# A change to a kernel

A Trainium2 kernel in raw Bass. Each change is traced through the code before it is run; then its result is given, and at the end why.

## The inputs

From the reference program:

~~~python
D_MODEL = 1024
BATCH = 1
SEQ = 512
DEPTH = 1
HEAD_DIM = 64
BLOCK = 128
RMS_EPS = 1e-6
SUBLN_EPS = 1e-5
A_HEADS = 4
A_QK = A_HEADS * 2 * HEAD_DIM
A_WIDTH = A_HEADS * 2 * HEAD_DIM
B_HEADS = 8
B_KV_HEADS = 2
B_GROUP = B_HEADS // B_KV_HEADS
B_WIDTH = B_HEADS * HEAD_DIM
B_KV = B_KV_HEADS * HEAD_DIM
WINDOW = 128
C_HEADS = 8
C_WIDTH = C_HEADS * HEAD_DIM
N_BRANCH = 3
SPLITS = (A_QK, A_QK, A_WIDTH, A_WIDTH,
          B_WIDTH, B_KV, B_KV, B_WIDTH,
          C_WIDTH, C_WIDTH, C_WIDTH, C_HEADS, C_WIDTH,
          N_BRANCH * D_MODEL)
D_IN = sum(SPLITS)
D_MIX = D_MODEL
RG_WIDTH = 3 * D_MIX // 8
HG_WIDTH = 3 * D_MIX // 8
SC_WIDTH = D_MIX - RG_WIDTH - HG_WIDTH
RG_HEADS = RG_WIDTH // HEAD_DIM
HG_HEADS = HG_WIDTH // HEAD_DIM
RG_CONV = 4
SC_CONV = 3
FFN_CONV = 3
RG_C = 8.0
HG_CHUNK = 64
D_FF = 2816
PLE_DIM = 256
EPS = 1e-6
N_PROJ = sum(PROJ_SIZES)
PROJ_SPLITS = [int(s) for s in np.cumsum(PROJ_SIZES)[:-1]]
_drawn_inputs = setup_inputs
def setup_inputs(seed=0):
    out = dict(first_inputs(seed))
    for name, value in second_inputs(seed + 1).items():
        if name != "x":
            out[name + "_2"] = value
    return out
def setup_inputs(seed=0):
    import zlib
    import numpy as np
    out = dict(_drawn_inputs(seed))
    spreads = {}
    factors = {'b_forget': 4.293,
     'lambda_k1': 5.141,
     'lambda_q2': 5.392,
     'subln_gain': 3.149,
     'sinks': 5.693,
     'rg_b_r_2': 23.66,
     'rg_b_i_2': 8.0,
     'mix_out_gain_2': 4.162,
     'norm_ffn_gain_2': 4.993,
     'final_norm_gain_2': 8.078}
    for name, (base, spread) in spreads.items():
        noise = np.random.default_rng([zlib.crc32(name.encode()), seed]).standard_normal(out[name].shape)
        drawn = base * np.exp(spread * noise) if base else spread * noise
        out[name] = __import__('jax').numpy.asarray(drawn.astype(out[name].dtype))
    for name, factor in factors.items():
        out[name] = (out[name] * factor).astype(out[name].dtype)
    return out
~~~

## The kernel

This version passes the check below. Parts that the changes do not touch are left out, as marked.

~~~python
import math
from contextlib import ExitStack
import numpy as np
import concourse.bass as bass
from concourse import mybir
F32 = mybir.dt.float32
F32R = mybir.dt.float32r
U8 = mybir.dt.uint8
ALU = mybir.AluOpType
ACT = mybir.ActivationFunctionType
P = 128
T = 512
H = T // 2
KD = 8
BLK = 4
NEG = -1.0e30
LOWEST = -3.0e38
LEVELS = [8, 16, 32]
# ... lines 19 to 25 stand in the diff
LAM_INIT = 0.8 - 0.6 * math.exp(-0.3 * 0)
QA, KA, VA, GA, QB, KB, VB, GB, QC, KC, VC, FC, GC, GM = (
    0, 512, 1024, 1536, 2048, 2560, 2688, 2816, 3328, 3840, 4352, 4864, 4872, 5384)
AU, AG, BQ, BF, BV, BG, CB, CC, CV = 0, 384, 768, 1152, 1536, 1920, 2304, 2560, 2816
COLUMN = {"qA": QA, "kA": KA, "gateA": GA, "qB": QB, "kB": KB, "vBt": VB, "gateB": GB, "qC": QC, "gateC": GC,
          "au": AU, "ag": AG, "bq": BQ, "bf": BF, "bg": BG, "cb": CB, "cc": CC, "cv": CV}
VEC = {}
def _vec_table():
    at = 0
# ... lines 35 to 42 left out
def plan_units():
    units = []
    def fm(name, col, width=P, nk=KD):
        units.append([(name, k, col, width) for k in range(nk)])
    def tm(name, col, nb):
        for k in range(KD):
            units.append([(name, k, col + P * e, P) for e in range(nb)])
# ... lines 50 to 52 left out
    for k in range(KD):
        units.append([("win", k, VC + P * e, P) for e in range(4)] + [("win", k, FC, 8)])
# ... lines 55 to 72 left out
    for d in range(8):
# ... lines 74 to 76 left out
        units.append([(n, k, P * d, P) for n in ("up_c", "up_a") for k in range(4)])
        units.append([("up_b", k, P * d, P) for k in range(4)])
    for d in range(2):
        fm("wo", P * d, nk=7)
    units.append([("wo", 7, P * d, P) for d in range(2)])
    for d in range(2, 8):
        fm("wo", P * d)
    for c in (BF, BQ):
# ... lines 85 to 97 stand in the diff
        fm("ffn_up", 2816 + P * j)
    for d in range(8):
        for k in range(0, NPAIR, 8):
            units.append([("ffn_dn", kk, P * d, P) for kk in range(k, min(k + 8, NPAIR))])
    units.append([("ple_p", k, P * d, P) for d in range(4) for k in range(2)])
    units.append([("ple_p", k, P * d, P) for d in range(4, 8) for k in range(2)])
# ... lines 104 to 111 left out
class Plan:
    def __init__(self):
# ... lines 114 to 122 left out
        self.bank, self.before, self.holder, self.turn = {}, {}, {}, {}
        self.split_next = 0
        self.held, self.kept, self.clock, self.score_banks = {}, {}, 0, (4, 5, 6)
        self.slot_of, self.slot_user, self.slot_before, self.slots = {}, {}, {}, 0
        self.background, self.heads, self.gates, self.ticks = [], [], [], 0
        self.stages()
# ... lines 129 to 139 stand in the diff
        self.turn[ring] = n + 1
        self.hold(banks[n % len(banks)], tile)
    def take_any(self, tile, keep=False):
        bank = min((b for b in range(8) if b not in self.kept), key=lambda b: self.held.get(b, -1))
# ... lines 144 to 150 left out
    def hold(self, bank, tile):
        self.bank[tile] = bank
        self.before[tile] = self.holder.get(bank)
# ... lines 154 to 156 left out
    def split_to(self, last):
        while self.split_next <= min(last, len(self.units) - 1):
            self.add("split", self.split_next)
            self.split_next += 1
    def enter(self, mat, k, col):
        u, _, begins, _ = self.where[mat, k, col]
        if begins:
            self.split_to(u + LOOK)
    def proj(self, tile, mat, col, ks=range(KD), start=True, stop=True, between=None):
        for i, k in enumerate(ks):
            self.enter(mat, k, col)
            self.add("proj", tile, mat, col, k, start and i == 0, stop and i == len(ks) - 1, i == len(ks) - 1)
            if between:
                between(i)
    def tile(self, ring, tile, mat="win", between=None):
        self.take(ring, tile)
        self.proj(tile, mat, COLUMN[tile[0]] + P * tile[1], between=between)
# ... lines 174 to 180 stand in the diff
        while gens:
            try:
                next(gens[0])
# ... lines 184 to 186 left out
    def tick(self, i=None):
        if i in (1, 5, None):
            self.advance(self.gates)
        if i in (3, 7, None):
            self.advance(self.heads)
    def pipeline(self, groups):
        n, kind = len(groups), groups[0][0][0]
        for g in groups[0:2]:
            for u in g:
# ... lines 196 to 204 stand in the diff
                        self.take("S", ("scores", *u, m))
                if kind != "A":
# ... lines 207 to 215 stand in the diff
                if j == 0:
                    self.take("Y", y)
                self.add("values", kind, h, j)
                if j == 3 and kind != "A":
# ... lines 220 to 234 stand in the diff
        together = [units] if len(units) * wd <= T else [[u] for u in units]
        for us in together:
            slot = self.slots % (4 if kind == "C" else 3)
            self.slots += 1
            for n, u in enumerate(us):
                self.slot_of[u] = slot, n * wd
            self.slot_before[us[0]] = self.slot_user.get(slot)
            self.slot_user[slot] = us[-1]
            self.take("S", ("turn", *us[0]))
            self.add("turn", *us)
    def stages(self):
        add, take = self.add, self.take
# ... lines 247 to 252 left out
        for m in range(4):
            take("main", ("kC", m))
# ... lines 255 to 257 left out
        take("S", ("norm1",))
# ... lines 259 to 261 left out
        self.tile("S", ("qC", 0))
        take("S", ("columns1",))
# ... lines 264 to 266 left out
        self.tile("S", ("qC", 1))
        add("out", "qC", 1)
        for m in range(4):
            take("main", ("vC", m))
        take("Y", ("vF", 0))
        for m in range(1, 4):
            take("S", ("vF", m))
# ... lines 274 to 285 stand in the diff
        self.tile("main", ("qC", 2), between=sums)
        add("out", "qC", 2)
        self.tile("main", ("qC", 3))
        add("out", "qC", 3)
        take("S", ("cq",))
        add("cq")
# ... lines 292 to 301 stand in the diff
            take("main", ("vA", m))
        for k in range(KD):
            self.enter("win", k, VA)
            add("vA", k)
            self.step()
# ... lines 307 to 318 stand in the diff
                add("vB")
        self.background.append(self.pipeline(b))
# ... lines 321 to 330 stand in the diff
            gate("gateC", "yC", t)
        add("masks_in")
        for d in range(3):
            for j in range(3):
                gm(d, j)
# ... lines 336 to 339 left out
        while self.background:
            self.step()
        add("rg_const")
        for d in range(8):
            if d >= 3:
                for j in range(3):
                    gm(d, j)
            for n in "cab":
                take("main", ("up", n, d))
                self.proj(("up", n, d), "up_" + n, P * d, range(4))
# ... lines 350 to 352 left out
        for d in range(2):
            take("main", ("wo", d))
            self.proj(("wo", d), "wo", P * d, range(7), stop=False)
        for d in range(8):
            if d < 2:
                self.proj(("wo", d), "wo", P * d, [7], start=False)
            else:
                take("main", ("wo", d))
                self.proj(("wo", d), "wo", P * d)
            add("wo_out", d)
        self.second(add, take)
    def second(self, add, take):
        tick, take, release = self.tick, self.take_any, self.release
        def tile(name, t, between=None):
            take((name, t), keep=True)
            self.proj((name, t), "win2", COLUMN[name] + P * t, between=between)
        def tile_out(name, t, between=None):
            tile(name, t, between)
            add(name + "_out", t)
            release((name, t))
# ... lines 373 to 387 left out
        for t in range(3):
            tile("bq", t)
            if t == 0:
                take(("columns2",))
                add("columns2")
# ... lines 393 to 409 stand in the diff
            release(("bv", m))
        for t in range(3):
            tile_out("au", t, tick)
        self.gates.append(self.rg_steps())
        self.residuals = 0
        def residual():
            add("residual", self.residuals)
            self.residuals += 1
        for name in ("cc", "cv"):
            for t in range(2):
                tile_out(name, t, tick)
# ... lines 421 to 464 stand in the diff
            add("wout_out", d)
            release(("wout", d))
        add("begin3")
        for j in range(NPAIR):
            for half in range(2):
                take(("ffn", half, j))
                self.proj(("ffn", half, j), "ffn_up", 2816 * half + P * j)
# ... lines 472 to 477 left out
        for d in range(8):
            take(("down", d))
            self.proj(("down", d), "ffn_dn", P * d, range(NPAIR))
            add("down_out", d)
        for d in range(8):
            take(("pp", d))
            self.proj(("pp", d), "ple_p", P * d, range(2))
            add("pp_out", d)
        for d in range(6):
            take(("pg", d, 0))
            self.proj(("pg", d, 0), "ple_g", P * d)
# ... lines 489 to 508 left out
    def head_norms(self, groups):
        for i in range(len(groups) + 1):
            if i < len(groups):
                for k in groups[i]:
                    self.take_any(("head", k))
                    self.add("head_sums", k)
            for k in groups[i - 1] if i else ():
                if 3 <= k < 6:
                    self.add("head_scaled", k)
# ... lines 518 to 524 stand in the diff
        for h in (8, 16, 32, 64):
            for p in range(3):
                if p == 0 or h == 64 and p == 2:
                    for s in range(2):
                        take(("hg", h, s, p), keep=True)
                add("hg_scores", h, p)
                add("level", h, p)
# ... lines 532 to 536 left out
            yield
        for ps in ((0,), (1, 2)):
# ... lines 539 to 542 left out
            yield
        yield
# ... lines 545 to 547 left out
        yield
        for i in range(2):
            for s in range(2):
                take(("hg", 128, s, 2 * i))
            for p in (0, 1) if i == 0 else (2,):
                add("far_scores", 128, p)
                add("level", 128, p)
        yield
        add("far_values", 128, 0)
        add("far_values", 128, 1)
        for p in range(3):
# ... lines 559 to 562 left out
                add("far_values", 256, p - 1)
            yield
            if p == 0:
# ... lines 566 to 574 stand in the diff
            for g in range(2):
                self.take_any(("rg", t, g))
                add("rg_gate", t, g)
            yield
        for t in range(3):
            add("rg_decay", t)
            yield
        add("rg_root")
        for t in range(3):
            add("rg_scan", t)
            yield
class Ledger:
# ... lines 587 to 589 left out
    def up(self, name, *points, by=1):
        self.count[name] = self.count.get(name, 0) + by
        for p in points:
            self.made[p] = (name, self.count[name])
        return self.handles.get(name), by
    def at(self, *point):
        if self.points is None:
            return None, 1
        name, value = self.points.get(point, (None, 1))
        return self.handles.get(name), value
    def last(self, name):
        return self.handles.get(name), self.count[name]
class Engine:
    def __init__(self, do):
        self.do, self.passed = do, {}
    def wait_ge(self, handle, value):
        if handle is not None and self.passed.get(handle.name, 0) < value:
            self.passed[handle.name] = value
            self.do.wait_ge(handle, value)
# ... lines 609 to 614 left out
def build(nc, wall, xT, pT, vec, cst, cu8, rgw, out):
    plan = Plan()
    where, units, bank, before = plan.where, plan.units, plan.bank, plan.before
# ... lines 618 to 640 left out
    with ExitStack() as ctx:
# ... lines 642 to 656 left out
        def third(x, t):
            return x[:, T * t:T * t + T]
# ... lines 659 to 666 left out
        HH = ar("HH", KD * T, F32R)
        HL = ar("HL", KD * T, F32R)
# ... lines 669 to 684 left out
        hh = [HH[:, T * k:T * k + T] for k in range(KD)]
        hl = [HL[:, T * k:T * k + T] for k in range(KD)]
        a1 = Area(arena)
        qA, kA, vA, qC, kC, vC, qB = ([a1(f"{n}{t}", T)[:, :] for t in range(4)]
# ... lines 689 to 725 left out
        U3, A3, B3, G3 = (a2(n, 3 * T) for n in ("U3", "A3", "B3", "G3"))
# ... lines 727 to 794 left out
        def up(name, *points):
            return book.up(name, *points)
        def landing(name, *points):
            return book.up(name, *points, by=16)
        def at(*point):
            return book.at(*point)
# ... lines 801 to 806 left out
        def tensor(pe):
# ... lines 808 to 816 left out
            def proj(tile, mat, col, k, start, stop, ends):
                if tile[0] == "up":
                    n = tile[1].upper()
                    xh, xl, his, los = ([yhi[n, t] for t in range(4)], [ylo[n, t] for t in range(4)], "y_hi" + n,
                                        "y_lo" + n)
                else:
                    xh, xl, his, los = operands.get(tile[0], (hh, hl, "x_hi", "x_lo"))
                u, o, _, end = where[mat, k, col]
                hi, lo, b = whi[u % NS][:, o:o + P], wlo[u % NS][:, o:o + P], ps(*tile)
                if start:
                    free(tile)
                pe.wait_ge(*at("whi", u))
                pe.wait_ge(*at(his, k))
                pe.wait_ge(*at(los, k))
                pe.do.matmul(b, hi, xh[k], start=start, stop=False)
                pe.do.matmul(b, hi, xl[k], start=False, stop=False)
                pe.wait_ge(*at("wlo", u))
                m = pe.do.matmul(b, lo, xh[k], start=False, stop=stop)
                if end or ends:
                    m.then_inc(*up("proj", *[("used", u)] * end, *[("full", tile)] * ends))
            def kc_tiles(k):
                u = where["win", k, KC][0]
                for m in range(4):
# ... lines 840 to 849 left out
                    if m == 3 or k == KD - 1:
                        i.then_inc(*up("proj", ("full", ("kC", m)), ("used", u)))
# ... lines 852 to 863 left out
            def vc_tiles(k):
                u = where["win", k, VC][0]
                hi, lo = whi[u % NS], wlo[u % NS]
                for m in range(4):
# ... lines 868 to 879 left out
                    if m == 3 or k == KD - 1:
                        z.then_inc(*up("proj", ("full", ("vC", m)), ("used", u)))
            def token_tiles(name, col, nb, k, his, los):
                u = where["win2" if name == "bv" else "win", k, col][0]
                hi, lo = whi[u % NS][:, 0:nb * P], wlo[u % NS][:, 0:nb * P]
                for m in range(4):
# ... lines 886 to 896 left out
                    if m == 3 or k == KD - 1:
                        i.then_inc(*up("proj", ("full", (name, m)), ("used", u)))
# ... lines 899 to 912 left out
            def pair(one, two):
                kind, _, i = one
# ... lines 915 to 942 left out
            def turn(*units):
                tile = ("turn", *units[0])
                free(tile)
                for u in units:
                    p = Pr[soft[(*u, 0)] % 6]
                    o = plan.slot_of[u][1]
                    pe.wait_ge(*at("normal", u))
# ... lines 950 to 952 left out
            def values(kind, h, i):
# ... lines 954 to 960 left out
                for j in range(n):
                    for kd, hd, _ in us:
                        slot, at_col = plan.slot_of[kd, hd, i]
# ... lines 964 to 991 left out
            def rg_gate(t, g):
# ... lines 993 to 996 left out
                pe.do.matmul(ps("rg", t, g), RGW[:, c:c + P], third(U3, t), start=True, stop=True).then_inc(
# ... lines 998 to 1077 left out
            def head_sums(k):
                free(("head", k))
                pe.wait_ge(*at("head_square", k))
                sq = third(logs, k - 3) if 3 <= k < 6 else third(G3, k) if k < 3 else scc[k - 6]
                pe.do.matmul(ps("head", k), bdones, sq, start=True, stop=True).then_inc(
# ... lines 1083 to 1090 left out
            def half_tile(half, d):
# ... lines 1092 to 1094 left out
                for k in range(KD):
                    u, o, _, _ = where["ple_g", k, P * d]
# ... lines 1097 to 1104 left out
                z.then_inc(*up("proj", ("full", ("pg", d, half))))
# ... lines 1106 to 1116 left out
            follow({"proj": proj, "kC": kc_tiles, "norm1": first_sums,
                    "columns1": lambda: columns("columns1", rst, "rst"), "vC": vc_tiles,
                    "vA": lambda k: token_tiles("vA", VA, 4, k, "x_hi", "x_lo"),
                    "bv": lambda k: token_tiles("bv", BV, 3, k, "h2_hi", "h2_lo"),
                    "sums": forget_rows, "cq": forget_columns, "pair": pair, "scores": scores, "turn": turn, "values": values,
                    "late": late, "vB": turn_vb, "norms2": both_sums,
# ... lines 1123 to 1125 left out
                    "head_sums": head_sums, "norm3": ffn_sums, "half_tile": half_tile, "half_out": last_sums})
        def scalar(a):
            def tables(name):
                a.do.preload_act_table_set(name)
# ... lines 1130 to 1138 left out
            def first(k):
# ... lines 1140 to 1144 left out
                a.do.activation(sqs[(k - 1) % 2] if k else acc, xk[k], ACT.Square).then_inc(*up("a_norm", ("sq", k)))
# ... lines 1146 to 1148 left out
            def rsqrt(dst, src, bias, scale, *points, log=None):
                a.do.activation(dst, src, ACT.Ln, bias=bias, scale=scale).then_inc(*up("a_norm", *points))
                a.wait_ge(*last("a_norm"))
# ... lines 1152 to 1154 left out
            def norm1():
# ... lines 1156 to 1158 left out
                rsqrt(rst, ps("norm1"), eps6, 1.0 / 1024, ("empty", ("norm1",))).then_inc(*up("a_norm", ("rst",)))
            def x_norm(k):
                a.wait_ge(*at("x_normed", k))
                a.do.activation(hh[k], sqs[k % 2], ACT.Copy).then_inc(*up("xhi", ("x_hi", k)))
# ... lines 1163 to 1178 left out
            def out_tile(name, t):
# ... lines 1180 to 1187 left out
                if name[1] == "B" and name[0] != "v":
                    if name == "qB":
                        a.wait_ge(*at("neg_used", t + 4))
                    a.do.activation(head_h[name, t], ps(name, t), ACT.Copy,
                                    scale=0.125 if name == "qB" else 1.0).then_inc(*up("xhi", ("head_hi", name, t)))
# ... lines 1193 to 1220 left out
            def values(kind, h, i):
                if kind == "A" and i == 3:
# ... lines 1223 to 1225 left out
                    a.do.activation(Wr[h % 3], qA[h], ACT.Square).then_inc(*up("a_gate", ("ya_square", h)))
# ... lines 1227 to 1243 left out
            def gm_out(d, j):
                a.wait_ge(*at("full", ("gm", d, j)))
# ... lines 1246 to 1249 left out
                a.do.activation(GMs[(3 * d + j) % 9], ps("gm", d, j), ACT.Tanh, scale=0.5).then_inc(
# ... lines 1251 to 1265 left out
            def wo_out(d):
                a.wait_ge(*at("x_mixed", d))
                a.wait_ge(*at("gain2"))
                a.do.activation(hh[d], xk[d], ACT.Copy, scale=gain2[:, d:d + 1]).then_inc(*up("xhi", ("h2_hi", d)))
# ... lines 1270 to 1272 left out
                a.do.activation(o1, xk[d], ACT.Square).then_inc(*up("a_norm", ("sq1", d)))
                a.do.activation(o2, xk[d], ACT.Square, scale=vecs("final_gain", d)).then_inc(*up("a_norm", ("sq2", d)))
            def norms2():
                tables(LNEXP)
                a.wait_ge(*at("full", ("norm2a",)))
                rsqrt(r1, ps("norm2a"), eps6, 1.0 / 1024, ("empty", ("norm2a",))).then_inc(*up("a_norm", ("r1",)))
                a.wait_ge(*at("r2_raw"))
                rsqrt(r2, r2, eps6, 1.0 / 1024).then_inc(*up("a_norm", ("r2",)))
# ... lines 1281 to 1284 left out
            def forget(t):
# ... lines 1286 to 1291 left out
                a.do.activation(third(k3, t), f, ACT.Identity, bias=one, scale=-1.0).then_inc(*up("a_hg", ("k", t)))
            def bq_out(t):
                a.wait_ge(*at("bq", t))
                a.do.activation(third(q3, t), third(gs, t), ACT.Tanh, scale=0.5).then_inc(*up("a_hg", ("q_tanh", t)))
# ... lines 1296 to 1310 left out
            def query(t):
# ... lines 1312 to 1353 left out
            def rg_decay(t):
# ... lines 1355 to 1364 left out
                a.do.activation(u, x, ACT.Square).then_inc(*up("a_gate", ("rg_a2", t)))
            def rg_root():
                a.wait_ge(*at("rg_beta", 2))
                a.do.activation(G3[:, :], G3[:, :], ACT.Sqrt, scale=0.25).then_inc(*up("a_gate", ("rg_root",)))
                tables(EXPTANH)
# ... lines 1370 to 1373 left out
            def bg_out(t):
                a.wait_ge(*at("bg", t))
                a.wait_ge(*at("full", ("base", 2, 1)))
                a.do.activation(third(gs, t), third(B3, t), ACT.Tanh, scale=0.5).then_inc(
                    *up("a_gate", ("bg_tanh", t)))
            def ag_out(t):
                x = third(A3, t)
                a.wait_ge(*at("ag", t))
                a.do.activation(x, third(G3, t), ACT.Square).then_inc(*up("a_gate", ("ag_square", t)))
                a.wait_ge(*at("ag_cube", t))
                a.do.activation(x, x, ACT.Tanh, scale=0.7978845608028654 * 0.044715).then_inc(*up("a_gate", ("ag_tanh", t)))
            def cb_out(t):
                a.wait_ge(*at("cb", t))
                a.do.activation(scc[t], scy[t], ACT.Square).then_inc(*up("a_norm", ("head_square", 6 + t)))
            def squares_b():
                tables(LNEXP)
                for p in range(3):
# ... lines 1391 to 1406 stand in the diff
                a.do.activation(mixh[k], src, ACT.Copy).then_inc(*up("xhi", ("mix_hi", k)))
            def wout_out(d):
                a.wait_ge(*at("x_ffn", d))
                a.do.activation(hh[d], xk[d], ACT.Copy, scale=vecs("ffn_norm", d)).then_inc(*up("xhi", ("h3_hi", d)))
                if d > 2:
                    a.wait_ge(*at("sum3_step", d - 2))
                a.do.activation(acc3 if d == 0 else sq3[(d - 1) % 2], xk[d], ACT.Square).then_inc(
                    *up("a_norm", ("sq3", d)))
            def norm3():
                tables(LNEXP)
                a.wait_ge(*at("full", ("norm3",)))
                rsqrt(rff, ps("norm3"), eps6, 1.0 / 1024, ("empty", ("norm3",))).then_inc(*up("a_norm", ("rff",)))
# ... lines 1419 to 1430 left out
            def down_out(d):
                a.wait_ge(*at("x_down", d))
                a.do.activation(hh[d], xk[d], ACT.Copy).then_inc(*up("xhi", ("h4_hi", d)))
# ... lines 1434 to 1437 left out
            def embed(d, half):
# ... lines 1439 to 1447 left out
                if d < 6:
                    if d > 2:
                        a.wait_ge(*at("sum4_step", d - 2))
                    a.do.activation(acc4 if d == 0 else sq4[(d - 1) % 2], xk[d], ACT.Square).then_inc(
                        *up("a_norm", ("sq4", d)))
                    a.do.activation(PP[d], xk[d], ACT.Copy, scale=vecs("final2", d)).then_inc(
                        *up("a_out", ("x_final", d)))
                else:
                    a.wait_ge(*at("sum4"))
                    a.do.activation(sq4[d - 6][:, c], xk[d][:, c], ACT.Square).then_inc(
                        *up("a_norm", ("sq67", d, half)))
            def half_out(half):
                c = slice(H * half, H * half + H)
                tables(LNEXP)
                a.wait_ge(*at("full", ("norm4", half)))
                rsqrt(rs4[:, c], ps("norm4", half)[:, 0:H], eps6, 1.0 / 1024, ("empty", ("norm4", half))).then_inc(
                    *up("a_norm", ("rs4", half)))
            follow({"begin": begin, "split": split, "first": first, "lambda": lam_exp, "norm1": norm1, "x_norm": x_norm,
                    "vC_out": vc_out, "sums": sums, "kC_out": kc_out, "out": out_tile, "vA_out": va_out, "scores": scores, "turn": turn,
                    "vB": vb_out, "values": values, "late": late, "gate_out": gate_out, "gm_out": gm_out,
                    "rg_const": rg_const, "merged": merged, "wo_out": wo_out, "norms2": norms2, "bf_out": bf_out,
                    "forget": forget, "bq_out": bq_out, "decays": decays, "logs": logs_of, "inverse": inverse, "query": query, "base_far": base_far,
# ... lines 1470 to 1476 stand in the diff
        def vector(v):
            def mul(dst, x, y, *points, name="v_out"):
                v.do.tensor_tensor(dst, x, y, ALU.mult).then_inc(*up(name, *points))
            def add(dst, x, y, *points, name="v_out"):
                v.do.tensor_tensor(dst, x, y, ALU.add).then_inc(*up(name, *points))
# ... lines 1482 to 1492 left out
            def first(k):
# ... lines 1494 to 1496 left out
                fused(ml[k], xk[k], vecs("norm_gain", k), mh[k].bitcast(F32), ALU.mult, ALU.subtract, ("m_lo", k),
                      name="v_lo")
                if k:
# ... lines 1500 to 1502 left out
                    add(acc, acc, sqs[(k - 1) % 2], ("sq_step", k), *[("sq_sum",)] * (k == KD - 1), name="v_sq")
            def lam_dots():
# ... lines 1505 to 1512 left out
                v.do.tensor_tensor(SM[:, 14:15], SM[:, 12:13], SM[:, 13:14], ALU.subtract).then_inc(*up("v_small"))
# ... lines 1514 to 1519 left out
            def kc_out(m):
                v.wait_ge(*at("full", ("kC", m)))
                mul(kC[m], ps("kC", m), rst, ("kC", m), ("empty", ("kC", m)))
                for n in {0: (), 1: (0,), 2: (1,), 3: (2, 3)}[m]:
                    v.wait_ge(*at("head_hi", "kC", n))
                    v.do.tensor_tensor(head_l["kC", n], kC[n], head_h["kC", n].bitcast(F32), ALU.subtract).then_inc(
                        *up("v_lo", ("head_lo", "kC", n)))
# ... lines 1527 to 1530 left out
            def out_tile(name, t):
# ... lines 1532 to 1535 left out
                elif name in ("qB", "kB"):
                    v.wait_ge(*at("head_hi", name, t))
                    fused(head_l[name, t], ps(name, t), 0.125 if name == "qB" else 1.0, head_h[name, t].bitcast(F32),
                          ALU.mult, ALU.subtract, ("head_lo", name, t), ("empty", (name, t)), name="v_lo")
            def x_norm(k):
                v.wait_ge(*at("rst"))
                v.wait_ge(*at("sq_sum"))
# ... lines 1543 to 1548 stand in the diff
                    v.do.tensor_copy(CQ[:, 8 * m:8 * m + 8], ps("vF", m)[:, 256:264]).then_inc(
                        *up("v_small", ("fc", m)))
            def sums():
                fx, fn, fa = (GMs[i][0:8, :] for i in range(3))
# ... lines 1553 to 1561 left out
                v.do.tensor_tensor(fn, fn, fa, ALU.subtract).then_inc(*up("v_small"))
# ... lines 1563 to 1570 left out
            def pre(kind, h, i):
# ... lines 1572 to 1612 left out
            def normal(kind, h, i):
# ... lines 1614 to 1656 left out
            def rg_const():
# ... lines 1658 to 1662 left out
                v.do.tensor_tensor(lb, vecs("hg_lb", 0, 3), vecs("hg_lb", 0, 3), ALU.subtract).then_inc(
                    *up("v_small", ("lb_zero",)))
                v.wait_ge(*at("rg_ln"))
                v.do.tensor_tensor(sl, sl, nn, ALU.subtract).then_inc(*up("v_small"))
# ... lines 1667 to 1676 left out
                v.do.tensor_tensor(lbv, lb, lb, ALU.subtract).then_inc(*up("v_small"))
                v.wait_ge(*last("v_small"))
                affine(olbh, lbv, -0.5, 0.5, ALU.mult, ALU.add, ("lb",))
            def up_out(n, d):
# ... lines 1681 to 1683 left out
                v.wait_ge(*at("gm", d, j))
                fused(g, g, 1.0, ps("up", n, d), ALU.add, ALU.mult, ("empty", ("up", n, d)), name="v_up")
# ... lines 1686 to 1750 left out
            def query(t):
# ... lines 1752 to 1783 left out
            def level(h, p):
# ... lines 1785 to 1843 left out
            def rg_scan(t):
# ... lines 1845 to 1848 left out
                v.do.tensor_tensor_scan(third(U3, t), third(A3, t), b, 0.0, ALU.mult, ALU.add).then_inc(
# ... lines 1850 to 1871 left out
            def ag_out(t):
                g, x, u = third(G3, t), third(A3, t), third(U3, t)
                v.wait_ge(*at("full", ("ag", t)))
                v.wait_ge(*at("rg", t))
                mul(g, ps("ag", t), r3, ("ag", t), ("empty", ("ag", t)), name="v_gate")
# ... lines 1877 to 1882 left out
            def cb_out(t):
                v.wait_ge(*at("full", ("cb", t)))
                v.wait_ge(*at("cv_scaled", t))
                mul(scy[t], ps("cb", t), scy[t], ("cb", t), ("empty", ("cb", t)), name="v_conv")
# ... lines 1887 to 1890 left out
            def head_out(k):
                src = third(U3, k) if k < 3 else third(k3, k - 3) if k < 6 else scy[k - 6]
                dst, sq = src, third(G3, k) if k < 3 else None if k < 6 else scc[k - 6]
                if 3 <= k < 6:
                    v.wait_ge(*at("mix_hi", k))
                    v.do.tensor_tensor(mixl[k], dst, mixh[k].bitcast(F32), ALU.subtract).then_inc(
# ... lines 1897 to 1900 left out
            def wout_out(d):
                v.wait_ge(*at("full", ("wout", d)))
                v.wait_ge(*at("x_res", d))
                add(xk[d], ps("wout", d), xk[d], ("x_ffn", d), ("empty", ("wout", d)))
# ... lines 1905 to 1911 left out
            def begin3():
                v.wait_ge(*at("full", ("wout", 7)))
# ... lines 1914 to 1938 left out
            def p_in():
                v.wait_ge(*at("p"))
                v.wait_ge(*at("p_hi", 0))
                v.do.tensor_tensor(PL[:, :], PR[:, :], PH[:, :].bitcast(F32), ALU.subtract).then_inc(
# ... lines 1943 to 1969 left out
            follow({"begin": begin, "first": first, "lambda": lam_dots, "norm1": norm1, "kC_out": kc_out,
                    "columns1": columns1, "out": out_tile, "x_norm": x_norm, "fc": forget_copies, "sums": sums,
                    "cq": forget_columns, "pre": pre, "scores": scores, "normal": normal, "values": values,
# ... lines 1973 to 1975 left out
                    "query": query, "base_near": base_near, "level": level, "hg_scores": hg_scores, "base_scores": base_scores, "au_out": au_out,
                    "rg_decay": rg_decay, "rg_scan": rg_scan, "cc_out": cc_out, "cv_out": cv_out, "bg_out": bg_out,
                    "ag_out": ag_out, "cb_out": cb_out, "head_scaled": head_scaled, "head_out": head_out, "wout_out": wout_out, "begin3": begin3,
                    "conv": ffn_conv, "swish": swish, "product": product, "p_in": p_in, "down_out": down_out,
                    "embed": embed, "half_out": half_out})
        def pool(g):
            def lower(lo, x, hi, name, point):
                g.do.tensor_tensor(lo, x, hi.bitcast(F32), ALU.subtract).then_inc(*up(name, point))
# ... lines 1984 to 1987 left out
                lower(wlo[u % NS][:, 0:n], raw[u % NR][:, 0:n], whi[u % NS][:, 0:n], "wlo", ("wlo", u))
            def out_tile(name, t):
                if name == "qC":
# ... lines 1991 to 1996 stand in the diff
                n, th = name[-1], THr[thread[name, t] % 3]
                g.wait_ge(*at("y_hi" + n, t))
                lower(ylo[n, t], th, yhi[n, t], "g_lo", ("y_lo" + n, t))
# ... lines 2000 to 2010 left out
            def level(h, p):
# ... lines 2012 to 2031 left out
            def head_out(k):
# ... lines 2033 to 2051 left out
        def sync(s):
# ... lines 2053 to 2069 left out
            def pre(kind, h, i):
# ... lines 2071 to 2079 left out
            def masks():
                s.wait_ge(*at("x_lo", KD - 1))
# ... lines 2082 to 2115 left out
        def _(eng):
            sync(Engine(eng))
        @block.scalar
        def _(eng):
            scalar(Engine(eng))
        @block.vector
        def _(eng):
            vector(Engine(eng))
        @block.gpsimd
        def _(eng):
            pool(Engine(eng))
        @block.tensor
        def _(eng):
            tensor(Engine(eng))
def constants():
# ... lines 2131 to 2137 left out
    cb = np.arange(256)[None, :]
# ... lines 2139 to 2143 left out
    for h in LEVELS:
        t = np.arange(64).reshape(-1, 2, h)[:, 1, :].ravel()[None, :]
        m = (s % 64 // (2 * h) == t // (2 * h)) & (s % (2 * h) < h)
        u8.append(np.tile(m, (1, 12)))
    t = np.arange(P)[None, :]
    u8.append(np.tile((s // 8 == t // 8) & (s <= t), (1, 4)))
    return np.ascontiguousarray(cst), np.ascontiguousarray(np.concatenate(u8, 1).astype(np.float32))
def kernel(**inputs):
# ... lines 2152 to 2156 left out
    heads = [h for t in range(4) for h in (t, t + 4)]
# ... lines 2158 to 2190 left out
    for n, a in arrays.items():
        arrays[n] = _np.ascontiguousarray(a)
        aps.append(nc.dram_tensor(f"in_{n}", a.shape, _mybir.dt.from_np(a.dtype), kind="ExternalInput").ap())
# ... lines 2194 to 2197 left out
~~~

## The check

Each version is built for the chip and then run in the instruction-level simulator with its race detector on. The run must end, and the outputs must be finite and agree with the reference within bounds. A version can fail by a data race, a semaphore race, a deadlock, NaN or inf, wrong values, a read of memory that it has not written, or a refusal by the build. The simulator fills memory that was never written with NaN and refuses most reads of bytes that still belong to an earlier tile.

## Change 1, to the kernel above

~~~diff
--- before.py
+++ after.py
@@ -19,7 +19,8 @@
 MASKS = len(LEVELS) * 384 + 512
 BALANCE = 13
 TOTALS = {2: 0, 4: 768, 8: 1152, 16: 1344, 32: 1440, 64: 1488, 128: 1512}
-WK = [3, 4, 5, 0, 1, 2, 6, 7]
+WK = [3, 4, 5, 6, 7, 0, 1, 2]
+NFIRST = 5
 NPAIR = 22
 NR, NS, LOOK = 5, 6, 5
 LNEXP, EXPTANH = "natural_log_exp_and_others", "exp_and_others"
@@ -85,13 +86,13 @@
         for t in range(3):
             fm("win2", c + P * t)
     tm("win2", BV, 3)
-    for c, n in ((AU, 3), (CC, 2), (CV, 2), (BG, 3), (AG, 3), (CB, 2)):
+    for c, n in ((AU, 3), (CC, 2), (CV, 2), (CB, 2), (BG, 3), (AG, 3)):
         for t in range(n):
             fm("win2", c + P * t)
-    for ks in (WK[:3], WK[3:6], WK[6:]):
-        for d in range(3):
+    for ks in (WK[:4], WK[4:]):
+        for d in range(NFIRST):
             units.append([("wout", k, P * d, P) for k in ks])
-    for d in range(3, 8):
+    for d in range(NFIRST, 8):
         units.append([("wout", k, P * d, P) for k in WK])
     for j in range(NPAIR):
         fm("ffn_up", P * j)
@@ -129,11 +130,11 @@
     def add(self, *step):
         self.steps.append(step)
     def take(self, ring, tile):
-        banks = {"main": (0, 1, 2, 3), "first3": (0, 1, 2), "S": (), "Y": (7,), "m3": (0, 1, 2), "x5": (3, 4, 5, 6, 7),
+        banks = {"main": (0, 1, 2, 3), "first2": (0, 1), "S": (), "Y": (7,), "m3": (0, 1, 2), "x5": (3, 4, 5, 6, 7),
                  "x4": (3, 4), "all": (0, 1, 2, 3, 4, 5, 6, 7)}[ring]
         if ring == "S":
             banks = self.score_banks
-        if ring in ("S", "main", "first3"):
+        if ring in ("S", "main", "first2"):
             self.hold(min(banks, key=lambda b: self.held.get(b, -1)), tile)
             return
         n = self.turn.get(ring, 0)
@@ -174,7 +175,7 @@
     def step(self):
         self.advance(self.background)
     def slot(self, i):
-        if i == 7:
+        if i in (3, 7):
             self.step()
     @staticmethod
     def advance(gens):
@@ -196,9 +197,6 @@
                 self.add("pre", *u)
         for i in range(0, n + 6, 2):
             two = groups[i:i + 2]
-            if 0 < i <= n:
-                for u in groups[i - 1]:
-                    self.add("normal", *u)
             for g in two:
                 for u in g:
                     for m in range(2 if kind == "A" else 1):
@@ -207,9 +205,6 @@
                     self.add("pair", *g)
                 for u in g:
                     self.add("scores", *u)
-            for g in groups[i + 2:i + 4]:
-                for u in g:
-                    self.add("pre", *u)
             for g in groups[i - 4:i - 2] if i >= 4 else ():
                 _, h, j = g[-1]
                 y = ("y" + kind, h if kind == "A" else h // 2 if kind == "C" else h % 4)
@@ -220,15 +215,21 @@
                     self.ready.add(y)
             for g in groups[i - 2:i] if i >= 2 else ():
                 self.turns(g)
-            if two:
-                for u in two[0]:
-                    self.add("normal", *u)
+            for u in two[0] if two else ():
+                self.add("normal", *u)
             if kind == "A" and i >= 6 and groups[i - 5][0][2] == 3:
                 h = groups[i - 5][0][1]
                 self.take("S", ("late", h))
                 self.add("late", h)
                 self.ready.add(("yA", h))
             yield
+            if two:
+                for u in two[1]:
+                    self.add("normal", *u)
+                for g in groups[i + 2:i + 4]:
+                    for u in g:
+                        self.add("pre", *u)
+                yield
     def turns(self, units):
         kind, _, j = units[0]
         wd = P * (min(j, 1) + 1) if kind == "B" else P * (j + 1)
@@ -274,12 +275,15 @@
         for k in range(KD):
             self.enter("win", k, VC)
             add("vC", k)
-            add("x_norm", k)
+            if k % 2 == 0:
+                add("x_norm", k // 2)
         add("fc")
         for half in range(2):
             for m in range(4):
                 add("vC_out", half, m)
         def sums(i):
+            if i % 2 == 0:
+                add("x_norm", 4 + i // 2)
             if i == 5:
                 take("S", ("sums",))
                 add("sums")
@@ -292,10 +296,10 @@
         c, a, b = softmax_units()
         self.background.append(self.pipeline(c))
         add("masks")
-        self.score_banks = (4, 5, 6, 3)
+        self.score_banks = (4, 5, 6, 3, 2)
         for name in ("kA", "qA"):
             for t in range(4):
-                self.tile("first3", (name, t), between=None if (name, t) == ("kA", 0) else self.slot)
+                self.tile("first2", (name, t), between=None if name == "kA" and t < 2 else self.slot)
                 add("out", name, t)
         self.score_banks = (4, 5, 6)
         for m in range(4):
@@ -307,12 +311,12 @@
         for m in range(4):
             add("vA_out", m)
         self.background.append(self.pipeline(a))
-        self.score_banks = (4, 5, 6, 3)
+        self.score_banks = (4, 5, 6, 3, 2)
         for name in ("kB", "vBt"):
-            self.tile("first3", (name, 0), between=self.slot)
+            self.tile("first2", (name, 0), between=self.slot)
             add("out", name, 0)
         for t in range(4):
-            self.tile("first3", ("qB", t), between=self.slot)
+            self.tile("first2", ("qB", t), between=self.slot)
             add("out", "qB", t)
             if t == 0:
                 take("S", ("vB",))
@@ -321,10 +325,10 @@
         def gate(name, y, t):
             while (y, t) not in self.ready:
                 self.step()
-            self.tile("first3", (name, t), between=self.slot)
+            self.tile("first2", (name, t), between=self.slot)
             add("gate_out", name, t)
         def gm(d, j):
-            take("first3" if self.background else "main", ("gm", d, j))
+            take("first2" if self.background else "main", ("gm", d, j))
             self.proj(("gm", d, j), "win", GM + 1024 * j + P * d, between=self.slot)
             add("gm_out", d, j)
         for t in range(4):
@@ -393,17 +397,19 @@
                 add("log_sums")
             add("bq_out", t)
             release(("bq", t))
-            if t == 1:
+            if t:
+                add("level", 4, t - 1)
+            add("query", t)
+            if t == 0:
                 add("inverse")
-            add("query", t)
-            add("level", 4, t)
+        add("level", 4, 2)
         self.heads.append(self.hgrn_steps())
         for m in range(4):
             take(("bv", m), keep=True)
         for k in range(KD):
             self.enter("win2", k, BV)
             add("bv", k)
-            if k in (2, 5, 7):
+            if k in (3, 5, 7):
                 self.advance(self.heads)
         for m in range(4):
             add("bv_out", m)
@@ -421,44 +427,46 @@
                 residual()
         while self.gates or self.heads:
             tick()
+        def norm_steps():
+            add("squares_b")
+            yield
+            yield from self.head_norms([[3, 4], [5, 6], [], [7]])
+        self.heads.append(norm_steps())
+        for t in range(2):
+            tile_out("cb", t, tick)
         for t in range(3):
             tile_out("bg", t, tick)
+            while self.heads:
+                tick()
             if t:
                 add("head_out", 2 + t)
             residual()
         for t in range(3):
-            tile("ag", t, tick)
+            tile("ag", t)
             if t == 0:
                 add("head_out", 5)
-            if self.residuals < KD:
                 residual()
             add("ag_out", t)
             release(("ag", t))
-        self.mixed = {3, 4, 5}
-        def norm_steps():
-            add("squares_a")
-            yield
-            yield
-            yield from self.head_norms([[0, 1], [2]])
-        def later():
-            yield
-            yield from self.head_norms([[6, 7]])
-        self.heads.append(norm_steps())
-        for t in range(2):
-            tile_out("cb", t, tick)
-        self.heads.append(later())
-        for d in range(3):
+        def last_norms():
+            for _ in range(4):
+                yield
+            for t in range(3):
+                add("square_a", t)
+                yield
+                take(("head", t))
+                add("head_sums", t)
+                yield
+                add("head_out", t)
+        self.heads.append(last_norms())
+        for d in range(NFIRST):
             take(("wout", d), keep=True)
-        for ks in (WK[:3], WK[3:6]):
-            while not all(k in self.mixed for k in ks):
-                tick()
-            for d in range(3):
-                self.proj(("wout", d), "wout", P * d, ks, start=ks[0] == 3, stop=False, between=lambda i: tick())
+            self.proj(("wout", d), "wout", P * d, WK[:4], stop=False, between=lambda i: tick())
         while self.heads:
             tick()
         for d in range(8):
-            if d < 3:
-                self.proj(("wout", d), "wout", P * d, WK[6:], start=False)
+            if d < NFIRST:
+                self.proj(("wout", d), "wout", P * d, WK[4:], start=False)
             else:
                 take(("wout", d), keep=True)
                 self.proj(("wout", d), "wout", P * d, WK)
@@ -518,7 +526,6 @@
                     self.release(("o", k - 3))
                 else:
                     self.add("head_out", k)
-                    self.mixed.add(k)
             yield
     def hgrn_steps(self):
         add, take, release = self.add, self.take_any, self.release
@@ -566,9 +573,6 @@
                 add("far_values", 128, 2)
         add("far_values", 256, 2)
         yield
-        add("squares_b")
-        yield
-        yield from self.head_norms([[3, 4], [5]])
     def rg_steps(self):
         add = self.add
         for t in range(3):
@@ -1391,16 +1395,18 @@
                     a.wait_ge(*at("full", ("o", 2)))
                     a.do.activation(third(logs, p), ps("o", p), ACT.Square).then_inc(
                         *up("a_norm", ("head_square", 3 + p)))
-            def squares_a():
-                for t in range(3):
-                    a.wait_ge(*at("rg_y", t))
-                    a.do.activation(third(G3, t), third(U3, t), ACT.Square).then_inc(
-                        *up("a_norm", ("head_square", t)))
+            def square_a(t):
+                if t == 0:
+                    tables(LNEXP)
+                a.wait_ge(*at("rg_y", t))
+                a.do.activation(third(G3, t), third(U3, t), ACT.Square).then_inc(*up("a_norm", ("head_square", t)))
             def head_sums(k):
                 sq = third(logs, k - 3) if 3 <= k < 6 else third(G3, k) if k < 3 else scc[k - 6]
                 a.wait_ge(*at("full", ("head", k)))
                 rsqrt(sq, ps("head", k), eps6, 1.0 / 64, ("empty", ("head", k)),
                       log=half_log if 3 <= k < 6 else None).then_inc(*up("a_norm", ("head_scale", k)))
+                if k == 7:
+                    tables(EXPTANH)
             def head_out(k):
                 src = third(k3, k - 3) if 3 <= k < 6 else third(U3, k) if k < 3 else scy[k - 6]
                 a.wait_ge(*at("head", k))
@@ -1470,7 +1476,7 @@
                     "hg_scores": hg_scores,
                     "far_scores": far_scores, "bv_out": bv_out, "rg_gate": rg_gate, "rg_decay": rg_decay,
                     "rg_root": rg_root, "residual": residual, "bg_out": bg_out, "ag_out": ag_out, "cb_out": cb_out,
-                    "squares_b": squares_b, "squares_a": squares_a, "head_sums": head_sums, "head_out": head_out,
+                    "squares_b": squares_b, "square_a": square_a, "head_sums": head_sums, "head_out": head_out,
                     "wout_out": wout_out, "norm3": norm3, "swish": swish, "product": product, "p_in": p_in,
                     "down_out": down_out, "pp_out": pp_out, "embed": embed, "half_out": half_out,
                     "exp_tables": lambda: tables(EXPTANH)})
@@ -1543,6 +1549,10 @@
                 if k > 1:
                     v.wait_ge(*at("x_lo", k - 2))
                 fused(sqs[k % 2], xk[k], vecs("norm_gain", k), rst, ALU.mult, ALU.mult, ("x_normed", k), name="v_norm")
+                for n in {2: (1,), 4: (3,), 6: (5,), 7: (7,)}.get(k, ()):
+                    v.wait_ge(*at("x_hi", n))
+                    v.do.tensor_tensor(hl[n], sqs[n % 2], hh[n].bitcast(F32), ALU.subtract).then_inc(
+                        *up("v_lo", ("x_lo", n)))
             def forget_copies():
                 for m in range(4):
                     v.wait_ge(*at("full", ("vC", m)))
@@ -1991,6 +2001,8 @@
                     g.wait_ge(*at("head_hi", "qC", t))
                     lower(head_l["qC", t], qC[t], head_h["qC", t], "g_lo", ("head_lo", "qC", t))
             def x_norm(k):
+                if k % 2:
+                    return
                 g.wait_ge(*at("x_hi", k))
                 lower(hl[k], sqs[k % 2], hh[k], "g_lo", ("x_lo", k))
             def gate_out(name, t):
~~~

### Trace

1. The diff, in order.
 - WK becomes [3,4,5,6,7,0,1,2] and NFIRST = 5. "win2" units move CB ahead of BG and AG. "wout" units become WK[:4] then WK[4:] for d < 5.
 - Ring "first3" becomes "first2", banks (0, 1). Score banks widen to (4,5,6,3,2) in two stretches.
 - `slot` steps at 3 and 7. `pipeline` moves the second `normal` and `pre`, and yields twice per iteration.
 - `x_norm` 0..3 run in the vC loop, and 4..7 run between the products of qC 2.
 - "inverse", "query" and "level" 4 change order; `bv` advances at 3, 5, 7.
 - `second`: cb moves first, norms are split in two generators, and five wout tiles are kept.
 - Scalar: `square_a(t)` and table loads. Vector and pool: odd `x_lo` moves from pool (g_lo) to vector (v_lo).

2. Units against use. The plan enters ("wout", k, 128d) for k = 3,4,5,6 at d = 0..4, then 7,0,1,2 for d = 0..4, then whole rows from d = 5. That is the unit order. A unit is 4 × 128 = 512 columns, less than the 1024 of a full row. cb, bg, ag are entered in their unit order. This closes.

3. Do the five wout accumulations stay intact? Each is taken with `keep=True`, so each holds its own bank, and 8 − 5 = 3 banks remain for ("head", t). The first call has start at k = 3 with `stop=False`; the second has `start=False`. A head matmul with `start=True` falls in another bank, so its clearing cannot touch these bits. The second call overwrites the ("full", tile) point with the later count.

4. Is each head square made before its sum? `norm_steps` gets 2 advances per tile (i = 3, 7).
 - cb 0: squares_b, then an empty one.
 - cb 1: sums 3,4, then sums 5,6, after `cb_out` 0 made square 6.
 - bg 0: the empty group, then sum 7, after `cb_out` 1.
 Scalar `head_sums(7)` then loads EXPTANH, and `bg_out` 0 with Tanh follows it in plan order. Tables fit: `square_a(0)` returns to LNEXP after the last `ag_out`.

5. `last_norms`: one advance per wout tile (i = 3 of 0..3), four empty, and the fifth is `square_a(0)`; `while self.heads` drains the rest. It waits ("rg_y", t) as the removed `squares_a` did. Residuals: 4 for cc and cv, 3 for bg, 1 for ag 0, which makes 8 = KD.

6. The pipeline. At iteration i, normals of the first group precede the first yield, and normals of the second and `pre` of i+2, i+3 precede the second. Scores of i+2 therefore come after their `pre`, and turns of groups i, i+1 come after both normals. `two[1]` needs an even group count; `softmax_units` is not printed, though 32 C units in pairs would give 16.

7. Can scores and turns block each other, with more iterations now under three banks during vA? For C, four units per iteration are numbered 4q..4q+3, and Pr has 6 slots. Units 4q and 4q+1 reuse slots turned in iteration q−1. Units 4q+2 and 4q+3 need the turns of 4q−4 and 4q−3. With banks x, y, z, x for the scores, the first turn takes y, emptied after unit 4q+1 without needing any blocked unit. Its completion lets unit 4q+2 empty z for the second turn. No cycle appears. Five banks only lengthen the reuse distance. vA taking banks 2 and 3 waits through `before`, on tiles whose reader is already in the plan.

8. HGRN order: level 4 now follows query of the next tile, and inverse follows query 0. The bodies of `query`, `level` and `inverse` are not printed, so overlaps of scratch there cannot be decided.

9. `x_norm` on vector. Trip k = 2: waits x_lo 0 (g_lo), writes sqs[0], waits x_hi 1, and computes hl[1] from sqs[1]. Trip 3: waits x_lo 1 (v_lo, just made), writes sqs[1]. Trip 6: waits x_lo 4, writes sqs[0], does hl[5]. Trip 7: waits x_lo 5, writes sqs[1], waits x_hi 7, does hl[7]. x_hi k follows x_normed k, so hh and sqs are ready. PE asks x_lo per k, even from g_lo and odd from v_lo, through `pe.wait_ge(*at(los, k))`. This ring closes by itself.

10. Who used the old property that all eight x_lo came from one in-order engine? In sync: `s.wait_ge(*at("x_lo", KD - 1))` at the head of `masks`. Before, x_lo 7 was pool's last, so every pool read of sqs[0] and sqs[1] preceded it. Now x_lo 7 is a v_lo count. Does vector's x_lo 7 imply pool's x_lo 6? Vector trip 7 waits only x_lo 5 and x_hi 7, and trip 6 waited x_lo 4. No printed wait on that path reaches x_lo 6, in which pool still reads sqs[0] through `lower(hl[k], sqs[k % 2], hh[k], ...)`.

11. Does another sync wait cover it? Pool's split of unit u1+6, entered at qC 3, comes after x_norm 6. Loading a raw slot (NR = 5) should wait on a unit five back from the one loaded; the loading lines are not printed, so which split sync has waited for by `masks` cannot be decided. The Trainium skill, in its architecture overview, says engines are synchronised only by semaphores, so vector's count cannot stand for pool's read.

12. Does the mask transfer write those bytes? Its destination (lines 2082 on) is left out. Waiting for the last x_lo is likely meant to free bytes x_lo reads: sqs is the temporary. The constants are float32, 3 × 384 + 512 = 1664 columns, 6656 bytes, against 2048 for one sqs half, so a destination over sqs would likely cover both halves. This is inference, and an unprinted further wait could close it.

13. Weighing. Wout, head norms, banks and pipeline close on printed lines. The weak place is the `masks` guard: it now orders the DMA behind vector's x_lo 7 but not pool's x_lo 6. If the destination covers sqs[0], the detector should report an unordered DMA write against pool's read. HGRN's unseen scratch is second. The forecast is a data race, with real doubt because the destination is not printed.

Verdict before the run: it fails with a data race (chance of passing: 42 in 100).

### Result

The version passed the check. It also gave the right result on a Trainium2 chip.

## Why change 1 passed

A near version deadlocked:

~~~text
DeadlockException: Deadlock detected!
simulate(): machine quiescent with 18 timeline(s) still parked — deadlock:
  Core 0: ACT waits for PE, PE waits for ACT.
  Core 0: ACT is stuck at I-2599 (Activation, kernel.py:1154): summed (Sem134) is 11 a
~~~

From that version to this one:

~~~diff
--- before.py
+++ after.py
@@ -431,5 +431,5 @@
             add("squares_b")
             yield
-            yield from self.head_norms([[3, 4], [5, 6], [7]])
+            yield from self.head_norms([[3, 4], [5, 6], [], [7]])
         self.heads.append(norm_steps())
         for t in range(2):
~~~

The place easiest to break is head sum 7. PE's `head_sums(k)` waits `at("head_square", k)`. For k = 7 that square is made by ACT in `cb_out(1)`, which signals `("head_square", 6 + t)`. In the plan, `cb_out` 1 comes only after the whole cb 1 projection.

One `yield` stands after `add("squares_b")`, and `tick` advances heads at i = 3 and 7. So cb 0 plans squares_b, then sums 3 and 4. At i = 3, cb 1 plans sums 5 and 6; square 6 comes from `cb_out` 0.

In the near version, i = 7 of cb 1 then plans sum 7, before `cb_out` 1. PE waits for square 7. ACT, following the same plan, waits in its own `head_sums` for `("full", ("head", 7))` before it reaches `cb_out` 1. This is the message's "ACT waits for PE, PE waits for ACT"; the stuck Activation on `summed` is likely the one behind that wait.

The empty group in `[[3, 4], [5, 6], [], [7]]` uses up that advance. Sum 7 falls at i = 3 of bg 0, after `cb_out` 1. The rule comes from the code: both engines follow one plan, so where the producer's engine would first wait for the waiter's own result, as ACT does here for sum 7, the producer must be planned before its waiter. ACT's `if k == 7` table load also still precedes `bg_out` 0.

The trace in hindsight. Step 13 went wrong. Step 10 rightly saw that `s.wait_ge(*at("x_lo", KD - 1))` no longer implies pool's x_lo 6, but the steps after it leaned on the masks' transfer landing on `sqs`. No printed line names that destination, and the loading lines, whose waits on pool's splits can cover x_lo 6, are not printed either, so the forecast rested on a guess; the run reported no race.

Step 4 is also false: "squares_b, then an empty one" counts an advance that does not exist. With one `yield`, cb 0 already plans sums 3 and 4, and the empty list is what holds sum 7 back until bg 0. Under the step's schedule the empty list would have no purpose, which should have prompted a recount.

Step 5 miscounts too. `between=lambda i: tick()` passes no i, so heads advance at each of the four products, not once per wout tile. `square_a(0)` is the fifth advance, at the first product of the second tile, and `last_norms` ends on the eleventh, in the third. The order still holds.

Step 8 has one order wrong: `add("level", 4, t - 1)` stands before `add("query", t)`, so level 4 of a tile now follows the next tile's `bq_out` but still precedes its `query`.

To carry over. When generator steps are interleaved with a projection, count the advances and check that each step which waits on a tile's output is planned after that tile's `_out` step, for every engine that follows the plan. An unprinted destination should not carry a forecast of a race.
